# A change to a kernel

A Trainium2 kernel in Tile for eight cores. Each change is traced through the code before it is run; then its result is given, and at the end why.

## The inputs

From the reference program:

~~~python
D_MODEL = 1024
BATCH = 1
SEQ = 1024
DEPTH = 1
N_MIXERS = 3
CHUNK = 64
Q_BLOCK = 128
RMS_EPS = 1e-6
LN_EPS = 1e-5
CONV_WIDTH = D_MODEL
CONV_K = 31
FOX_HEAD_DIM = 64
FOX_HEADS = D_MODEL // FOX_HEAD_DIM
FOX_WIDTH = FOX_HEADS * FOX_HEAD_DIM
SSM_WIDTH = D_MODEL
SSM_GROUP = 16
SSM_GROUPS = SSM_WIDTH // SSM_GROUP
SSM_STATE = 64
DT_MIN = 1e-3
DT_MAX = 1e-1
N_CONV_LAYERS = len(range(0, DEPTH, N_MIXERS))
N_FOX_LAYERS = len(range(1, DEPTH, N_MIXERS))
N_SSM_LAYERS = len(range(2, DEPTH, N_MIXERS))
kernel_name = "interleaved_conv_fox_s5_trunk"
~~~

The reference program's inputs, by name, type and shape, before any split over the cores:

~~~text
x: bfloat16 [1, 1024, 1024]
norm_g: bfloat16 [1, 1024]
a_w_in: bfloat16 [1, 1024, 3072]
a_conv_w: bfloat16 [1, 31, 1024]
a_conv_b: bfloat16 [1, 1024]
a_ln_g: bfloat16 [1, 1024]
a_ln_b: bfloat16 [1, 1024]
a_w_out: bfloat16 [1, 1024, 1024]
b_w_in: bfloat16 [0, 1024, 4112]
b_f_bias: bfloat16 [0, 16]
b_q_norm: bfloat16 [0, 64]
b_k_norm: bfloat16 [0, 64]
b_w_out: bfloat16 [0, 1024, 1024]
c_w_in: bfloat16 [0, 1024, 2048]
c_log_dt: bfloat16 [0, 64]
c_a_re: bfloat16 [0, 64, 64]
c_a_im: bfloat16 [0, 64, 64]
c_b_re: bfloat16 [0, 64, 64, 16]
c_b_im: bfloat16 [0, 64, 64, 16]
c_c_re: bfloat16 [0, 64, 16, 64]
c_c_im: bfloat16 [0, 64, 16, 64]
c_d: bfloat16 [0, 1024]
c_w_glu: bfloat16 [0, 1024, 1024]
c_b_glu: bfloat16 [0, 1024]
c_w_out: bfloat16 [0, 1024, 1024]
~~~

## The kernel

This version passes the check below.

~~~python
from contextlib import ExitStack
import numpy as np
import ml_dtypes
import concourse.bass as bass
from concourse import mybir
from concourse.masks import make_identity
from concourse.libnrt import PhysicalAddress, logical_to_physical_core_id, get_dma_mask_from_physical
BF = mybir.dt.bfloat16
F32 = mybir.dt.float32
ACTF = mybir.ActivationFunctionType
ALU = mybir.AluOpType
ET = mybir.EngineType
SYNC_CLASS = mybir.DependencyClass.Sync
SYNC_REASON = mybir.DependencyReason.DATA
GROUP = [list(range(8))]
AXES = ("core_a", "core_b", "hbm")
D = 1024
KT = 8
TAPS = 31
PIECES = ((0,), (1,), (2,), (3,), (4,), (5,), (6,), (7,))
ND = 5
NT = 4 * TAPS
DEPTH = 6
QUARTERS = (0, 2, 1, 3)
PARTS = (64, 32, 32)
RMS_EPS = 1e-6
LN_EPS = 1e-5
def input_shard_spec():
    return {
        "a_conv_w": (None, None, AXES),
        "a_conv_b": (None, AXES),
    }
def const_table():
    sel = np.zeros((128, 2, 8 * ND), np.float32)
    for g in range(4):
        for tap in range(TAPS):
            for half in range(2):
                j = 30 - tap + g + 4 * half
                if j < 8 * ND:
                    sel[g * TAPS + tap, half, j] = 0.5
    chan = np.zeros((128, 16), np.float32)
    chan[np.arange(128), np.arange(128) % 16] = 1.0
    grp = np.zeros((128, 4), np.float32)
    for g in range(4):
        grp[g * TAPS:(g + 1) * TAPS, g] = 1.0
    rep = np.zeros((128, 128), np.float32)
    for g in range(4):
        rep[np.arange(TAPS), g * TAPS + np.arange(TAPS)] = 1.0
    pad = np.zeros((128, 256 - 148 - 16 * ND), np.float32)
    return np.concatenate([sel.reshape(128, -1), chan, grp, rep, pad], axis=1).astype(ml_dtypes.bfloat16)
def peers(arm):
    node = arm.node_id_4
    me = arm.logical % 8
    base = arm.logical - me
    src = logical_to_physical_core_id(arm.logical, node)
    res = []
    for r in range(8):
        d = logical_to_physical_core_id(base + r, node)
        res.append((PhysicalAddress.from_phys(d, node_id=node), get_dma_mask_from_physical(src, d)))
    return me, res
def near_far(res):
    near = [r for r in range(1, 8) if res[r][1] == 0xffff]
    return near, [r for r in range(1, 8) if r not in near]
def runs(ranks):
    spans = []
    for r in ranks:
        if spans and spans[-1][1] == r:
            spans[-1][1] = r + 1
        else:
            spans.append([r, r + 1])
    return spans
def kernel(tc, ins, outs):
    nc = tc.nc
    out = outs[0][0].rearrange("(s h) k -> s h k", h=8)
    x = ins["x"][0].rearrange("(s h) k -> h s k", h=8)
    w_in = ins["a_w_in"][0].rearrange("(kt k) n -> k kt n", k=128)
    w_out2 = ins["a_w_out"][0].rearrange("(b p h) n -> h p b n", p=128, h=2)
    w_out4 = ins["a_w_out"][0].rearrange("(b p h) n -> h p b n", p=128, h=4)
    PSUM = bass.MemoryType.PSUM
    ctab = nc.inline_tensor(const_table(), name="ctab")
    V, S, P, T = nc.vector, nc.scalar, nc.gpsimd, nc.tensor
    sync = nc.sync
    with ExitStack() as stack:
        p = stack.enter_context(tc.tile_pool(name="s", bufs=1))
        ps = stack.enter_context(tc.tile_pool(name="ps", bufs=1, space=PSUM))
        stack.enter_context(tc.manual_schedule(engines={ET.PE, ET.Activation, ET.DVE, ET.SP, ET.Pool}))
        def bank(i, name, shape, dt=F32):
            return ps.tile(shape, dt, tag=f"b{i}", name=name)
        def sb(name, shape, dt=BF):
            return p.tile(shape, dt, name=name)
        xo = sb("xo", [128, D])
        wab = [sb(f"wab{i}", [128, n, 2, 128]) for i, n in enumerate((4, 2, 2))]
        ws = [sb(f"ws{kt}", [128, 4, 2, 32]) for kt in range(KT)]
        wg = [sb(f"wg{i}", [128, D]) for i in range(KT)]
        wo = sb("wo", [128, 8, D])
        ct = sb("ct", [128, 256])
        par = sb("par", [8, 128])
        cw = sb("cw", [TAPS, 128])
        cbias = sb("cbias", [128, 128])
        lnb = sb("lnb", [128, D])
        lng = sb("lng", [128, D])
        V.memset(lnb[:], 0.0)
        identf = sb("identf", [128, 128], F32)
        make_identity(nc, identf[:])
        ident = sb("ident", [128, 128])
        V.tensor_copy(ident[:], identf[:])
        ident = ident[:]
        for arm in tc.SwitchCoreId([ET.SP], n=128):
            me = arm.logical % 8
            for i in range(2):
                sync.dma_start(out=xo[:, 512 * i:512 * i + 512], in_=x[me, :, 512 * i:512 * i + 512])
            for i, (k0, k1) in enumerate(((0, 4), (4, 6), (6, 8))):
                for a in range(2):
                    if (i, a) == (0, 1):
                        sync.dma_start(out=par[:], in_=ins["norm_g"][0].rearrange("(r c) -> r c", r=8))
                    sync.dma_start(out=wab[i][:, :, a, :], in_=w_in[:, k0:k1, a * D + me * 128:a * D + me * 128 + 128])
                if i == 0:
                    sync.dma_start(out=ct[:], in_=ctab[:, :])
                    sync.dma_start(out=cbias[:], in_=ins["a_conv_b"][0:1, :].broadcast_to([128, 128]))
        sync.dma_start(out=lnb[0:1, :], in_=ins["a_ln_b"][0:1, :])
        S.preload_act_table_set("silu_and_others")
        sel = ct[:, 0:16 * ND].rearrange("p (h j) -> p h j", h=2)
        chan = ct[:, 16 * ND:16 + 16 * ND]
        rep = ct[0:TAPS, 20 + 16 * ND:20 + 16 * ND + NT]
        hn = [sb(f"hn{i}", [128, 8, len(q), 128]) for i, q in enumerate(PIECES)]
        rall = sb("rall", [128, 8, 1], F32)
        recv = [sb(f"recv{i}", [128, 8, n]) for i, n in enumerate(PARTS)]
        G = sb("G", [128, 8, D])
        cc = stack.enter_context(tc.collective(replica_groups=GROUP, shared_outs=[t[:] for t in hn + recv + [rall, G]], sems=20))
        P.dma_start(out=cw[:], in_=ins["a_conv_w"][0])
        ones = sb("ones", [128, 128])
        V.memset(ones[:], 1.0)
        mhalf = sb("mhalf", [128, 1], F32)
        V.memset(mhalf[:], -0.5)
        uT = [sb(f"uT{o}", [128, 2, 132]) for o in range(4)]
        for o in range(4):
            V.memset(uT[o][:, :, 0:4], 0.0)
        bd = sb("bd", [128, KT, 12, 16])
        V.memset(bd[:, :, 0:4, :], 0.0)
        V.memset(bd[:, :, 8:12, :], 0.0)
        warm = bank(8, "warm", [128, 4, 128])
        def warm_up(n, dst=warm):
            for _ in range(n):
                T.matmul(dst[:, 0, :], lhsT=ident, rhs=ident, start=True, stop=True)
        warm_up(13)
        hnp = [sb(f"hno{i}", [128, n, 128]) for i, n in enumerate((1, 1, 2, 2, 2))]
        hno = [hnp[0][:, 0], hnp[1][:, 0]] + [hnp[kt // 2 + 1][:, kt % 2] for kt in range(2, 8)]
        xT = [bank(i + 1, f"xT{i}", [128, n, 128], BF) for i, n in enumerate((1, 1, 2, 2, 2))]
        for kt in range(KT):
            T.transpose(xT[kt if kt < 2 else kt // 2 + 1][:, 0 if kt < 2 else kt % 2, :], xo[:, kt * 128:(kt + 1) * 128], ident)
            if kt == 3:
                warm_up(1)
        for i in range(5):
            (V.tensor_copy if i % 2 else S.copy)(hnp[i][:], xT[i][:])
        def all_gather(i):
            inc = cc.remote_dma_broadcast_einops(
                hn[i][:].rearrange("k r t s -> k r (t s)"), hno[i],
                remote_sem=cc.sems[i], repeat="R P F -> S P R F")
            cc.wait_inc(cc.sems[i], inc, acquire=[hn[i][:]])
        for i in range(5):
            all_gather(i)
        parT = bank(6, "parT", [128, 8], BF)
        T.transpose(parT[:], par[:], ident[0:8, 0:8])
        prm = sb("prm", [128, 8], F32)
        V.tensor_copy(prm[:], parT[:])
        warm_up(7)
        ss = sb("ss", [128, 2], F32)
        sq = sb("sq", [128, D])
        V.scalar_tensor_tensor(out=sq[:, 512:], in0=xo[:, 512:], scalar=1.0 / D, in1=xo[:, 512:], op0=ALU.mult, op1=ALU.mult,
                               accum_out=ss[:, 1:2])
        def scale_w(kt):
            src = wab[max(kt // 2 - 1, 0)][:, kt if kt < 4 else kt % 2].rearrange("k a (j o) -> k o a j", o=4)
            if kt in (1, 3):
                V.tensor_scalar(out=ws[kt][:], in0=src, scalar1=prm[:, kt:kt + 1], scalar2=None, op0=ALU.mult)
            else:
                S.activation(out=ws[kt][:], in_=src, func=ACTF.Copy, scale=prm[:, kt:kt + 1])
        cwp = bank(7, "cwp", [128, 128])
        T.matmul(cwp[0:NT, :], lhsT=rep, rhs=cw[:], start=True, stop=True)
        cw4 = sb("cw4", [128, 128])
        for kt in range(2):
            scale_w(kt)
        S.copy(cw4[0:NT, :], cwp[0:NT, :])
        for kt in range(2, 4):
            scale_w(kt)
        grp = sb("grp", [128, 4], F32)
        V.tensor_copy(grp[:], ct[:, 16 + 16 * ND:20 + 16 * ND])
        for g in range(4):
            V.tensor_scalar(out=bd[0:NT, :, 4 + g, :].rearrange("p (o b) c -> p o b c", b=2),
                            in0=cw4[0:NT, :].rearrange("p (c b o) -> p o b c", b=2, o=4),
                            scalar1=grp[0:NT, g:g + 1], scalar2=None, op0=ALU.mult)
        S.activation(out=sq[:, 0:512], in_=xo[:, 0:512], func=ACTF.Square, scale=D ** -0.5, accum_out=ss[:, 0:1])
        rs = sb("rs", [128, 1], F32)
        V.tensor_scalar(out=rs[:], in0=ss[:, 0:1], scalar1=ss[:, 1:2], scalar2=RMS_EPS, op0=ALU.add, op1=ALU.add)
        rr = sb("rr", [128, 1], F32)
        P.tensor_tensor(out=rr[:], in0=rs[:], in1=mhalf[:], op=ALU.pow)
        z = [bank(1 + i, f"z{i}", [128, 8, 64]) for i in range(4)]
        def in_proj(i, os=range(4)):
            for t, kt in enumerate(PIECES[i]):
                for o in os:
                    for ph in range(8):
                        T.matmul(z[o][:, ph], lhsT=hn[i][:, ph, t, :], rhs=ws[kt][:, o].rearrange("k a j -> k (a j)"),
                                 start=(kt == 0 and ph == 0), stop=(kt == 7), skip_group_check=True)
        in_proj(0)
        inc = cc.remote_dma_broadcast_einops(rall[:].rearrange("p r o -> p r o"), rr[:], remote_sem=cc.sems[8], repeat="R P F -> S P R F")
        cc.wait_inc(cc.sems[8], inc, acquire=[rall[:]])
        rb = sb("rb", [128, 1])
        V.tensor_copy(rb[:], rr[:])
        for i in range(5, 8):
            all_gather(i)
        in_proj(1)
        tps = bank(5, "tps", [128, KT, 8 * ND])
        for b in range(KT):
            for half in range(2):
                T.matmul(tps[:, b, :], lhsT=bd[0:NT, b, 4 - 4 * half:12 - 4 * half].rearrange("p g c -> p (g c)"),
                         rhs=sel[0:NT, half, :], start=(b + half == 0), stop=(half == 1), skip_group_check=True)
        toep = sb("toep", [128, KT * ND, 8])
        V.tensor_copy(toep[:].rearrange("p a b -> p (a b)"), tps[:].rearrange("p a b -> p (a b)"))
        rqp = bank(6, "rqp", [128, 128])
        T.matmul(rqp[:], lhsT=rb[:].broadcast_to([128, 128]), rhs=ident, start=True, stop=True)
        rqb = sb("rqb", [128, 128])
        S.copy(rqb[:], rqp[:])
        hg = sb("hg", [128, KT, 128])
        def scale_own(kt):
            S.activation(out=hg[:, kt, :], in_=hno[kt], func=ACTF.Copy, scale=prm[:, kt:kt + 1])
        for kt in range(4):
            scale_own(kt)
        for kt in range(4, 8):
            scale_w(kt)
        for kt in range(4, 8):
            scale_own(kt)
        for i in range(2, 5):
            in_proj(i)
        W = [sb(f"W{o}", [128, 2 * ND, 16, 8]) for o in range(4)]
        gx = [sb(f"gx{i}", [128, 2, 128]) for i in range(4)]
        def build(eng, o):
            eng.tensor_tensor(out=W[o][:], in0=toep[:, 10 * o:10 * o + 10, None, :].broadcast_to([128, 10, 16, 8]),
                              in1=chan[:, None, :, None].broadcast_to([128, 10, 16, 8]), op=ALU.mult)
        def gate_rows(i):
            V.tensor_tensor(out=gx[i][:], in0=hg[:, 2 * i:2 * i + 2, :], in1=rqb[:, None, :].broadcast_to([128, 2, 128]), op=ALU.mult)
        build(V, 0)
        for t in [wg[i // 2][:, 512 * (i % 2):512 * (i % 2) + 1] for i in range(DEPTH)]:
            V.tensor_copy(t, W[0][:, 0, 0, 0:1])
        build(V, 2)
        build(P, 3)
        build(P, 1)
        for i in range(4):
            gate_rows(i)
        chain = []
        def load(**kw):
            i = sync.dma_start(**kw)
            if len(chain) >= DEPTH:
                tc.add_manual_dep(i.ins, chain[-DEPTH].ins.name, mybir.DependencyInfo(SYNC_CLASS, SYNC_REASON), reason="few loads in flight")
            chain.append(i)
        for i in range(KT):
            for h in range(2):
                load(out=wg[i][:, 512 * h:512 * h + 512], in_=w_in[:, i, 2 * D + 512 * h:2 * D + 512 * h + 512])
        load(out=lng[:], in_=ins["a_ln_g"][0:1, :].broadcast_to([128, D]))
        zr = [sb(f"zr{o}", [128, 8, 64]) for o in range(4)]
        th = [sb(f"th{o}", [128, 8, 32]) for o in range(4)]
        u = [sb(f"u{o}", [128, 8, 32]) for o in range(4)]
        send = [sb(f"send{i}", [128, 8, n]) for i, n in enumerate(PARTS)]
        sgT = [sb(f"sgT{i}", [128, n // 16, 128]) for i, n in enumerate(PARTS)]
        st = sb("st", [128, 3, 6], F32)
        mv = sb("mv", [128, 2], F32)
        y = [sb(f"y{n}", [128, 256]) for n in range(4)]
        def send_cols(i):
            inc = cc.remote_dma_broadcast_einops(recv[i][:], send[i][:], remote_sem=cc.sems[9 + i], rearrange="R P S F -> S P R F")
            cc.wait_inc(cc.sems[9 + i], inc, acquire=[recv[i][:]])
        zg = [bank(7, "zg0", [128, 4, 128]), bank(8, "zg1", [128, 2, 128])]
        first = (0, 4, 6, 8)
        def cols_of(ap, m):
            if m < 4:
                return ap.rearrange("k (b p h) -> k h b p", p=128, h=2)[:, 0, m]
            return ap.rearrange("k (b p h) -> k h b p", p=128, h=4)[:, 1 if m < 6 else 3, m % 2]
        def gate(kt, ms):
            for m in ms:
                i = 0 if m < 4 else 1 if m < 6 else 2
                T.matmul(zg[i][:, m - first[i], :], lhsT=cols_of(wg[kt][:], m), rhs=gx[kt // 2][:, kt % 2],
                         start=(kt == 0 and m == first[i]), stop=(kt == KT - 1), skip_group_check=True)
        def z_scale(o):
            V.tensor_tensor(out=zr[o][:], in0=z[o][:], in1=rall[:].broadcast_to([128, 8, 64]), op=ALU.mult)
            S.activation(out=th[o][:], in_=zr[o][:, :, 32:], func=ACTF.Tanh, scale=0.5)
        def glu(o):
            V.scalar_tensor_tensor(out=u[o][:], in0=th[o][:], scalar=1.0, in1=zr[o][:, :, 0:32], op0=ALU.add, op1=ALU.mult)
        def u_transpose(o, eng):
            pt = bank(5 + QUARTERS.index(o) % 2, f"pt{o}", [128, 2, 128], BF)
            for b in range(2):
                T.transpose(pt[:, b, :], u[o][:].rearrange("p h (c b) -> p (h c) b", b=2)[:, :, b], ident)
            eng(uT[o][:, :, 4:], pt[:])
        cv = [None] * 4
        def conv(o):
            cv[o] = bank(1 + o, f"cv{o}", [128, 2, 16, 8])
            for b in range(2):
                for d in range(ND):
                    T.matmul(cv[o][:, b].rearrange("p c h -> p (c h)"), lhsT=uT[o][:, b, 4 - d:132 - d],
                             rhs=W[o][:, b * ND + d].rearrange("p c h -> p (c h)"),
                             start=(b == 0 and d == 0), stop=(d == ND - 1), skip_group_check=True)
        def conv_out(o):
            if o % 2 == 0:
                dst = send[0][:].rearrange("p h (c b t) -> p t h c b", b=2, t=2)[:, o // 2]
            else:
                dst = send[1 + o // 2][:].rearrange("p h (c b) -> p h c b", b=2)
            return V.tensor_tensor(out=dst, in0=cv[o][:].rearrange("p b c h -> p h c b"),
                            in1=cbias[:].rearrange("p (c b o) -> p o c b", b=2, o=4)[:, o, None].broadcast_to([128, 8, 16, 2]), op=ALU.add)
        in_proj(5)
        for o in QUARTERS:
            in_proj(6, [o])
            in_proj(7, [o])
        a, b, c, d = QUARTERS
        z_scale(a)
        z_scale(b)
        glu(a)
        gate(0, range(6))
        gate(1, range(2))
        u_transpose(a, S.copy)
        z_scale(c)
        glu(b)
        gate(1, range(2, 6))
        gate(2, range(6))
        u_transpose(b, S.copy)
        z_scale(d)
        conv(a)
        glu(c)
        u_transpose(c, S.copy)
        conv(b)
        glu(d)
        conv_out(a)
        conv_out(b)
        send_cols(0)
        u_transpose(d, S.copy)
        conv(c)
        conv_out(c)
        send_cols(1)
        conv(d)
        last = conv_out(d)
        send_cols(2)
        chain[-DEPTH] = last
        late = []
        for n in range(4):
            cols = slice(n * 256, (n + 1) * 256)
            for m, src in ((0, w_out2[0, :, 0:2]), (2, w_out2[0, :, 2:4]), (4, w_out4[1]), (6, w_out4[3])):
                kw = dict(out=wo[:, m:m + 2, cols], in_=src[:, :, cols])
                if n == 3 and m > 0:
                    late.append(kw)
                else:
                    load(**kw)
        zg.append(bank(1, "zg2", [128, 2, 128]))
        nt = [bank(5, "nt0", [128, 4, 128]), bank(6, "nt1", [128, 2, 128]), bank(2, "nt2", [128, 2, 128])]
        for m in range(8):
            i = 0 if m < 4 else 1 if m < 6 else 2
            T.matmul(nt[i][:, m - first[i], :], lhsT=cols_of(lnb[:], m), rhs=ones[:],
                     start=(m == first[i]), stop=False, skip_group_check=True)
        for kt in range(3, KT):
            gate(kt, range(6))
        for kt in range(KT):
            gate(kt, range(6, 8))
        for i in range(3):
            S.activation(out=sgT[i][:], in_=zg[i][:], func=ACTF.Silu)
        for i in range(3):
            V.bn_stats(st[:, i, :], recv[i][:].rearrange("p r c -> p (r c)"))
            if i == 1:
                V.tensor_scalar(out=st[:, 0, 2:3], in0=st[:, 0, 2:3], scalar1=D * LN_EPS, scalar2=None, op0=ALU.add)
        V.bn_aggr(mv[:], st[:].rearrange("p a b -> p (a b)"))
        lr = sb("lr", [128, 1], F32)
        P.tensor_tensor(out=lr[:], in0=mv[:, 1:2], in1=mhalf[:], op=ALU.pow)
        xg = [sb(f"xg{i}", [128, 8 * n]) for i, n in enumerate(PARTS)]
        dl = sb("dl", [128, 128])
        sv = [sb(f"sv{i}", [128, n // 16, 128]) for i, n in enumerate(PARTS)]
        vT = [sb(f"vT{i}", [128, 2, 128]) for i in range(4)]
        yp = [[bank(3, "yp0a", [128, 128]), bank(4, "yp0b", [128, 128])]] + [[bank(b, f"yp{n}", [128, 256])] for n, b in ((1, 7), (2, 8), (3, 1))]
        gains = [lng[:].rearrange("p (i h) -> p h i", h=h)[:, o] for h, o in ((2, 0), (4, 1), (4, 3))]
        def out_proj(n):
            w = 256 // len(yp[n])
            for m in range(-1, 8):
                for i, t in enumerate(yp[n]):
                    c = slice(n * 256 + i * w, n * 256 + i * w + w)
                    T.matmul(t[:], lhsT=ident if m < 0 else vT[m // 2][:, m % 2, :], rhs=xo[:, c] if m < 0 else wo[:, m, c],
                             start=(m < 0), stop=(m == 7))
        for i in range(3):
            V.scalar_tensor_tensor(out=xg[i][:], in0=recv[i][:].rearrange("p r c -> p (r c)"), scalar=mv[:, 0:1], in1=gains[i],
                                   op0=ALU.subtract, op1=ALU.mult)
            if i == 0:
                V.tensor_scalar(out=dl[:], in0=ident, scalar1=lr[:], scalar2=None, op0=ALU.mult)
            for b in range(PARTS[i] // 16):
                T.matmul(nt[i][:, b, :], lhsT=xg[i][:, 128 * b:128 * b + 128], rhs=dl[:], start=False, stop=True, skip_group_check=True)
        for j, (i, b) in enumerate(((0, 0), (0, 2), (1, 0), (2, 0))):
            S.activation(out=sv[i][:, b:b + 2], in_=nt[i][:, b:b + 2], func=ACTF.Silu)
            V.tensor_tensor(out=vT[j][:], in0=sv[i][:, b:b + 2], in1=sgT[i][:, b:b + 2], op=ALU.mult)
        for n in range(4):
            if n == 3:
                for kw in late:
                    load(**kw)
            out_proj(n)
            for i, t in enumerate(yp[n]):
                w = 256 // len(yp[n])
                e = (S.copy if i else V.tensor_copy)(y[n][:, i * w:i * w + w], t[:])
            if n == 0:
                chain[-DEPTH] = e
        for arm in tc.SwitchCoreId([ET.Pool], n=128):
            me, res = peers(arm)
            dst, mask = res[0]
            near, far = near_far(res)
            for n in range(4):
                if me != 0:
                    cc.remote_dma(G[:, me, n * 256:(n + 1) * 256], y[n][:], remote_sem=cc.sems[(12 if mask == 0xffff else 16) + n],
                                  pid=dst.pnc, routing_id=dst.rid, dma_engine_mask=mask)
                else:
                    for grp_, sem in ((near, 12), (far, 16)):
                        cc.wait_inc(cc.sems[sem + n], sum(bin(res[r][1]).count("1") for r in grp_),
                                    acquire=[G[:, r, n * 256:(n + 1) * 256] for r in grp_])
        for arm in tc.SwitchCoreId([ET.SP, ET.Activation], n=128):
            me, res = peers(arm)
            if me == 0:
                near, far = near_far(res)
                for n in range(4):
                    S.dma_start(out=out[:, 0, n * 256:(n + 1) * 256], in_=y[n][:])
                for kind, n in ((1, 0), (2, 0), (1, 1), (2, 1), (1, 2), (2, 2), (1, 3), (2, 3)):
                    cols = slice(n * 256, (n + 1) * 256)
                    for a, b in runs(near if kind == 1 else far):
                        sync.dma_start(out=out[:, a:b, cols], in_=G[:, a:b, cols])
~~~

## The check

Each version is built for the chip and then run in the instruction-level simulator with its race detector on. The run must end, and the outputs must be finite and agree with the reference within bounds. A version can fail by a data race, a semaphore race, a deadlock, NaN or inf, wrong values, a read of memory that it has not written, or a refusal by the build. The simulator fills memory that was never written with NaN and refuses most reads of bytes that still belong to an earlier tile. Tile gives a tile its slot at its first write; tiles of one tag take their slots in the order in which the code first writes them, while other ready work may be reordered; a deadlock over slots is found when the kernel is built.

## Change 1, to the kernel above

~~~diff
--- before.py
+++ after.py
@@ -37,17 +37,14 @@
             for half in range(2):
                 j = 30 - tap + g + 4 * half
                 if j < 8 * ND:
-                    sel[g * TAPS + tap, half, j] = 0.5
+                    sel[g * TAPS + tap, half, j] = 1.0
     chan = np.zeros((128, 16), np.float32)
     chan[np.arange(128), np.arange(128) % 16] = 1.0
     grp = np.zeros((128, 4), np.float32)
     for g in range(4):
         grp[g * TAPS:(g + 1) * TAPS, g] = 1.0
-    rep = np.zeros((128, 128), np.float32)
-    for g in range(4):
-        rep[np.arange(TAPS), g * TAPS + np.arange(TAPS)] = 1.0
-    pad = np.zeros((128, 256 - 148 - 16 * ND), np.float32)
-    return np.concatenate([sel.reshape(128, -1), chan, grp, rep, pad], axis=1).astype(ml_dtypes.bfloat16)
+    pad = np.zeros((128, 256 - 20 - 16 * ND), np.float32)
+    return np.concatenate([sel.reshape(128, -1), chan, grp, pad], axis=1).astype(ml_dtypes.bfloat16)
 def peers(arm):
     node = arm.node_id_4
     me = arm.logical % 8
@@ -89,47 +86,48 @@
         def sb(name, shape, dt=BF):
             return p.tile(shape, dt, name=name)
         xo = sb("xo", [128, D])
-        wab = [sb(f"wab{i}", [128, n, 2, 128]) for i, n in enumerate((4, 2, 2))]
+        wab = [sb(f"wab{kt}", [128, 2, 128]) for kt in range(KT)]
         ws = [sb(f"ws{kt}", [128, 4, 2, 32]) for kt in range(KT)]
         wg = [sb(f"wg{i}", [128, D]) for i in range(KT)]
         wo = sb("wo", [128, 8, D])
         ct = sb("ct", [128, 256])
         par = sb("par", [8, 128])
-        cw = sb("cw", [TAPS, 128])
+        cw4 = sb("cw4", [128, 128])
         cbias = sb("cbias", [128, 128])
-        lnb = sb("lnb", [128, D])
+        lnp = sb("lnp", [128, D])
+        rowsel = sb("rowsel", [128, 2, 128])
         lng = sb("lng", [128, D])
-        V.memset(lnb[:], 0.0)
+        V.memset(lnp[:], 0.0)
         identf = sb("identf", [128, 128], F32)
         make_identity(nc, identf[:])
         ident = sb("ident", [128, 128])
         V.tensor_copy(ident[:], identf[:])
         ident = ident[:]
+        V.memset(rowsel[:], 0.0)
+        V.memset(rowsel[0:1, 0, :], 1.0)
+        V.memset(rowsel[32:33, 1, :], 1.0)
         for arm in tc.SwitchCoreId([ET.SP], n=128):
             me = arm.logical % 8
-            for i in range(2):
-                sync.dma_start(out=xo[:, 512 * i:512 * i + 512], in_=x[me, :, 512 * i:512 * i + 512])
-            for i, (k0, k1) in enumerate(((0, 4), (4, 6), (6, 8))):
-                for a in range(2):
-                    if (i, a) == (0, 1):
-                        sync.dma_start(out=par[:], in_=ins["norm_g"][0].rearrange("(r c) -> r c", r=8))
-                    sync.dma_start(out=wab[i][:, :, a, :], in_=w_in[:, k0:k1, a * D + me * 128:a * D + me * 128 + 128])
-                if i == 0:
+            sync.dma_start(out=xo[:, 0:256], in_=x[me, :, 0:256])
+            sync.dma_start(out=xo[:, 256:], in_=x[me, :, 256:])
+            for kt in range(KT):
+                sync.dma_start(out=wab[kt][:], in_=w_in[:, kt, 0:2 * D].rearrange("k (a d) -> k a d", a=2)[:, :, me * 128:me * 128 + 128])
+                if kt == 0:
+                    sync.dma_start(out=par[:], in_=ins["norm_g"][0].rearrange("(r c) -> r c", r=8))
+                elif kt == 1:
+                    sync.dma_start(out=lnp[0:1, :], in_=ins["a_ln_b"][0:1, :])
+                    sync.dma_start(out=lnp[32:33, :], in_=ins["a_ln_g"][0:1, :])
                     sync.dma_start(out=ct[:], in_=ctab[:, :])
-                    sync.dma_start(out=cbias[:], in_=ins["a_conv_b"][0:1, :].broadcast_to([128, 128]))
-        sync.dma_start(out=lnb[0:1, :], in_=ins["a_ln_b"][0:1, :])
-        S.preload_act_table_set("silu_and_others")
+            sync.dma_start(out=cbias[:], in_=ins["a_conv_b"][0:1, :].broadcast_to([128, 128]))
+        S.preload_act_table_set("sigmoid_and_others")
         sel = ct[:, 0:16 * ND].rearrange("p (h j) -> p h j", h=2)
         chan = ct[:, 16 * ND:16 + 16 * ND]
-        rep = ct[0:TAPS, 20 + 16 * ND:20 + 16 * ND + NT]
         hn = [sb(f"hn{i}", [128, 8, len(q), 128]) for i, q in enumerate(PIECES)]
         rall = sb("rall", [128, 8, 1], F32)
         recv = [sb(f"recv{i}", [128, 8, n]) for i, n in enumerate(PARTS)]
         G = sb("G", [128, 8, D])
         cc = stack.enter_context(tc.collective(replica_groups=GROUP, shared_outs=[t[:] for t in hn + recv + [rall, G]], sems=20))
-        P.dma_start(out=cw[:], in_=ins["a_conv_w"][0])
-        ones = sb("ones", [128, 128])
-        V.memset(ones[:], 1.0)
+        P.dma_start(out=cw4[0:NT, :].rearrange("(g t) c -> g t c", g=4), in_=ins["a_conv_w"][0:1].broadcast_to([4, TAPS, 128]))
         mhalf = sb("mhalf", [128, 1], F32)
         V.memset(mhalf[:], -0.5)
         uT = [sb(f"uT{o}", [128, 2, 132]) for o in range(4)]
@@ -138,14 +136,18 @@
         bd = sb("bd", [128, KT, 12, 16])
         V.memset(bd[:, :, 0:4, :], 0.0)
         V.memset(bd[:, :, 8:12, :], 0.0)
-        warm = bank(8, "warm", [128, 4, 128])
+        def cols_of(ap, m):
+            if m < 4:
+                return ap.rearrange("k (b p h) -> k h b p", p=128, h=2)[:, 0, m]
+            return ap.rearrange("k (b p h) -> k h b p", p=128, h=4)[:, 1 if m < 6 else 3, m % 2]
+        warm = bank(7, "warm", [128, 1, 128])
         def warm_up(n, dst=warm):
             for _ in range(n):
                 T.matmul(dst[:, 0, :], lhsT=ident, rhs=ident, start=True, stop=True)
         warm_up(13)
         hnp = [sb(f"hno{i}", [128, n, 128]) for i, n in enumerate((1, 1, 2, 2, 2))]
         hno = [hnp[0][:, 0], hnp[1][:, 0]] + [hnp[kt // 2 + 1][:, kt % 2] for kt in range(2, 8)]
-        xT = [bank(i + 1, f"xT{i}", [128, n, 128], BF) for i, n in enumerate((1, 1, 2, 2, 2))]
+        xT = [bank(t, f"xT{i}", [128, n, 128], BF) for i, (t, n) in enumerate(((0, 1), (1, 1), (2, 2), (3, 2), (5, 2)))]
         for kt in range(KT):
             T.transpose(xT[kt if kt < 2 else kt // 2 + 1][:, 0 if kt < 2 else kt % 2, :], xo[:, kt * 128:(kt + 1) * 128], ident)
             if kt == 3:
@@ -163,23 +165,26 @@
         T.transpose(parT[:], par[:], ident[0:8, 0:8])
         prm = sb("prm", [128, 8], F32)
         V.tensor_copy(prm[:], parT[:])
-        warm_up(7)
+        warm_up(3)
+        nt = [bank(4 + i, f"nt{i}", [128, 4, 128]) for i in range(2)]
+        for m in range(8):
+            T.matmul(nt[m // 4][:, m % 4, :], lhsT=cols_of(lnp[:], m), rhs=rowsel[:, 0, :],
+                     start=(m % 4 == 0), stop=False, skip_group_check=True)
+        lgp = [bank(6 + i, f"lgp{i}", [128, 512]) for i in range(2)]
+        for i in range(2):
+            T.matmul(lgp[i][:], lhsT=rowsel[:, 1, :], rhs=lnp[:, 512 * i:512 * i + 512], start=True, stop=True)
         ss = sb("ss", [128, 2], F32)
         sq = sb("sq", [128, D])
         V.scalar_tensor_tensor(out=sq[:, 512:], in0=xo[:, 512:], scalar=1.0 / D, in1=xo[:, 512:], op0=ALU.mult, op1=ALU.mult,
                                accum_out=ss[:, 1:2])
         def scale_w(kt):
-            src = wab[max(kt // 2 - 1, 0)][:, kt if kt < 4 else kt % 2].rearrange("k a (j o) -> k o a j", o=4)
+            src = wab[kt][:].rearrange("k a (j o) -> k o a j", o=4)
             if kt in (1, 3):
                 V.tensor_scalar(out=ws[kt][:], in0=src, scalar1=prm[:, kt:kt + 1], scalar2=None, op0=ALU.mult)
             else:
                 S.activation(out=ws[kt][:], in_=src, func=ACTF.Copy, scale=prm[:, kt:kt + 1])
-        cwp = bank(7, "cwp", [128, 128])
-        T.matmul(cwp[0:NT, :], lhsT=rep, rhs=cw[:], start=True, stop=True)
-        cw4 = sb("cw4", [128, 128])
         for kt in range(2):
             scale_w(kt)
-        S.copy(cw4[0:NT, :], cwp[0:NT, :])
         for kt in range(2, 4):
             scale_w(kt)
         grp = sb("grp", [128, 4], F32)
@@ -188,12 +193,14 @@
             V.tensor_scalar(out=bd[0:NT, :, 4 + g, :].rearrange("p (o b) c -> p o b c", b=2),
                             in0=cw4[0:NT, :].rearrange("p (c b o) -> p o b c", b=2, o=4),
                             scalar1=grp[0:NT, g:g + 1], scalar2=None, op0=ALU.mult)
+        for i in range(2):
+            S.copy(lng[:, 512 * i:512 * i + 512], lgp[i][:])
         S.activation(out=sq[:, 0:512], in_=xo[:, 0:512], func=ACTF.Square, scale=D ** -0.5, accum_out=ss[:, 0:1])
         rs = sb("rs", [128, 1], F32)
         V.tensor_scalar(out=rs[:], in0=ss[:, 0:1], scalar1=ss[:, 1:2], scalar2=RMS_EPS, op0=ALU.add, op1=ALU.add)
         rr = sb("rr", [128, 1], F32)
         P.tensor_tensor(out=rr[:], in0=rs[:], in1=mhalf[:], op=ALU.pow)
-        z = [bank(1 + i, f"z{i}", [128, 8, 64]) for i in range(4)]
+        z = [bank(i, f"z{i}", [128, 8, 64]) for i in range(4)]
         def in_proj(i, os=range(4)):
             for t, kt in enumerate(PIECES[i]):
                 for o in os:
@@ -208,14 +215,14 @@
         for i in range(5, 8):
             all_gather(i)
         in_proj(1)
-        tps = bank(5, "tps", [128, KT, 8 * ND])
+        tps = bank(6, "tps", [128, KT, 8 * ND])
         for b in range(KT):
             for half in range(2):
                 T.matmul(tps[:, b, :], lhsT=bd[0:NT, b, 4 - 4 * half:12 - 4 * half].rearrange("p g c -> p (g c)"),
                          rhs=sel[0:NT, half, :], start=(b + half == 0), stop=(half == 1), skip_group_check=True)
         toep = sb("toep", [128, KT * ND, 8])
         V.tensor_copy(toep[:].rearrange("p a b -> p (a b)"), tps[:].rearrange("p a b -> p (a b)"))
-        rqp = bank(6, "rqp", [128, 128])
+        rqp = bank(7, "rqp", [128, 128])
         T.matmul(rqp[:], lhsT=rb[:].broadcast_to([128, 128]), rhs=ident, start=True, stop=True)
         rqb = sb("rqb", [128, 128])
         S.copy(rqb[:], rqp[:])
@@ -254,42 +261,38 @@
         for i in range(KT):
             for h in range(2):
                 load(out=wg[i][:, 512 * h:512 * h + 512], in_=w_in[:, i, 2 * D + 512 * h:2 * D + 512 * h + 512])
-        load(out=lng[:], in_=ins["a_ln_g"][0:1, :].broadcast_to([128, D]))
         zr = [sb(f"zr{o}", [128, 8, 64]) for o in range(4)]
         th = [sb(f"th{o}", [128, 8, 32]) for o in range(4)]
         u = [sb(f"u{o}", [128, 8, 32]) for o in range(4)]
         send = [sb(f"send{i}", [128, 8, n]) for i, n in enumerate(PARTS)]
-        sgT = [sb(f"sgT{i}", [128, n // 16, 128]) for i, n in enumerate(PARTS)]
+        sgT = [sb(f"sgT{i}", [128, 4, 128]) for i in range(2)]
         st = sb("st", [128, 3, 6], F32)
         mv = sb("mv", [128, 2], F32)
         y = [sb(f"y{n}", [128, 256]) for n in range(4)]
         def send_cols(i):
             inc = cc.remote_dma_broadcast_einops(recv[i][:], send[i][:], remote_sem=cc.sems[9 + i], rearrange="R P S F -> S P R F")
             cc.wait_inc(cc.sems[9 + i], inc, acquire=[recv[i][:]])
-        zg = [bank(7, "zg0", [128, 4, 128]), bank(8, "zg1", [128, 2, 128])]
-        first = (0, 4, 6, 8)
-        def cols_of(ap, m):
-            if m < 4:
-                return ap.rearrange("k (b p h) -> k h b p", p=128, h=2)[:, 0, m]
-            return ap.rearrange("k (b p h) -> k h b p", p=128, h=4)[:, 1 if m < 6 else 3, m % 2]
+        zg = [bank(6 + i, f"zg{i}", [128, 4, 128]) for i in range(2)]
         def gate(kt, ms):
             for m in ms:
-                i = 0 if m < 4 else 1 if m < 6 else 2
-                T.matmul(zg[i][:, m - first[i], :], lhsT=cols_of(wg[kt][:], m), rhs=gx[kt // 2][:, kt % 2],
-                         start=(kt == 0 and m == first[i]), stop=(kt == KT - 1), skip_group_check=True)
+                T.matmul(zg[m // 4][:, m % 4, :], lhsT=cols_of(wg[kt][:], m), rhs=gx[kt // 2][:, kt % 2],
+                         start=(kt == 0 and m % 4 == 0), stop=(kt == KT - 1), skip_group_check=True)
         def z_scale(o):
             V.tensor_tensor(out=zr[o][:], in0=z[o][:], in1=rall[:].broadcast_to([128, 8, 64]), op=ALU.mult)
-            S.activation(out=th[o][:], in_=zr[o][:, :, 32:], func=ACTF.Tanh, scale=0.5)
+            S.activation(out=th[o][:], in_=zr[o][:, :, 32:], func=ACTF.Sigmoid)
         def glu(o):
-            V.scalar_tensor_tensor(out=u[o][:], in0=th[o][:], scalar=1.0, in1=zr[o][:, :, 0:32], op0=ALU.add, op1=ALU.mult)
-        def u_transpose(o, eng):
-            pt = bank(5 + QUARTERS.index(o) % 2, f"pt{o}", [128, 2, 128], BF)
+            V.tensor_tensor(out=u[o][:], in0=th[o][:], in1=zr[o][:, :, 0:32], op=ALU.mult)
+        cvp = [None] * 4
+        def u_transpose(o):
+            cvp[o] = bank(o, f"cv{o}", [128, 4, 128])
+            pt = cvp[o][:, 2:4]
             for b in range(2):
-                T.transpose(pt[:, b, :], u[o][:].rearrange("p h (c b) -> p (h c) b", b=2)[:, :, b], ident)
-            eng(uT[o][:, :, 4:], pt[:])
+                T.matmul(pt[:, b, :], lhsT=u[o][:].rearrange("p h (c b) -> p (h c) b", b=2)[:, :, b], rhs=ident,
+                         start=(b == 0), stop=True, skip_group_check=True)
+            S.copy(uT[o][:, :, 4:], pt)
         cv = [None] * 4
         def conv(o):
-            cv[o] = bank(1 + o, f"cv{o}", [128, 2, 16, 8])
+            cv[o] = cvp[o][:, 0:2].rearrange("p b (c h) -> p b c h", h=8)
             for b in range(2):
                 for d in range(ND):
                     T.matmul(cv[o][:, b].rearrange("p c h -> p (c h)"), lhsT=uT[o][:, b, 4 - d:132 - d],
@@ -300,7 +303,7 @@
                 dst = send[0][:].rearrange("p h (c b t) -> p t h c b", b=2, t=2)[:, o // 2]
             else:
                 dst = send[1 + o // 2][:].rearrange("p h (c b) -> p h c b", b=2)
-            return V.tensor_tensor(out=dst, in0=cv[o][:].rearrange("p b c h -> p h c b"),
+            return V.tensor_tensor(out=dst, in0=cv[o].rearrange("p b c h -> p h c b"),
                             in1=cbias[:].rearrange("p (c b o) -> p o c b", b=2, o=4)[:, o, None].broadcast_to([128, 8, 16, 2]), op=ALU.add)
         in_proj(5)
         for o in QUARTERS:
@@ -310,30 +313,29 @@
         z_scale(a)
         z_scale(b)
         glu(a)
+        u_transpose(a)
+        z_scale(c)
+        glu(b)
         gate(0, range(6))
         gate(1, range(2))
-        u_transpose(a, S.copy)
-        z_scale(c)
-        glu(b)
-        gate(1, range(2, 6))
-        gate(2, range(6))
-        u_transpose(b, S.copy)
+        u_transpose(b)
         z_scale(d)
         conv(a)
         glu(c)
-        u_transpose(c, S.copy)
+        u_transpose(c)
         conv(b)
         glu(d)
         conv_out(a)
+        u_transpose(d)
         conv_out(b)
         send_cols(0)
-        u_transpose(d, S.copy)
         conv(c)
         conv_out(c)
         send_cols(1)
         conv(d)
         last = conv_out(d)
         send_cols(2)
+        S.preload_act_table_set("silu_and_others")
         chain[-DEPTH] = last
         late = []
         for n in range(4):
@@ -344,18 +346,17 @@
                     late.append(kw)
                 else:
                     load(**kw)
-        zg.append(bank(1, "zg2", [128, 2, 128]))
-        nt = [bank(5, "nt0", [128, 4, 128]), bank(6, "nt1", [128, 2, 128]), bank(2, "nt2", [128, 2, 128])]
-        for m in range(8):
-            i = 0 if m < 4 else 1 if m < 6 else 2
-            T.matmul(nt[i][:, m - first[i], :], lhsT=cols_of(lnb[:], m), rhs=ones[:],
-                     start=(m == first[i]), stop=False, skip_group_check=True)
-        for kt in range(3, KT):
+        gate(1, range(2, 6))
+        for kt in range(2, 6):
             gate(kt, range(6))
-        for kt in range(KT):
-            gate(kt, range(6, 8))
-        for i in range(3):
-            S.activation(out=sgT[i][:], in_=zg[i][:], func=ACTF.Silu)
+        for i in range(2):
+            for kt in range(6, KT):
+                gate(kt, (2 * i, 2 * i + 1))
+        S.activation(out=sgT[0][:], in_=zg[0][:], func=ACTF.Silu)
+        for i in range(2, 4):
+            for kt in range(6 if i < 3 else 0, KT):
+                gate(kt, (2 * i, 2 * i + 1))
+        S.activation(out=sgT[1][:], in_=zg[1][:], func=ACTF.Silu)
         for i in range(3):
             V.bn_stats(st[:, i, :], recv[i][:].rearrange("p r c -> p (r c)"))
             if i == 1:
@@ -365,9 +366,9 @@
         P.tensor_tensor(out=lr[:], in0=mv[:, 1:2], in1=mhalf[:], op=ALU.pow)
         xg = [sb(f"xg{i}", [128, 8 * n]) for i, n in enumerate(PARTS)]
         dl = sb("dl", [128, 128])
-        sv = [sb(f"sv{i}", [128, n // 16, 128]) for i, n in enumerate(PARTS)]
+        sv = [sb(f"sv{i}", [128, 2, 128]) for i in range(4)]
         vT = [sb(f"vT{i}", [128, 2, 128]) for i in range(4)]
-        yp = [[bank(3, "yp0a", [128, 128]), bank(4, "yp0b", [128, 128])]] + [[bank(b, f"yp{n}", [128, 256])] for n, b in ((1, 7), (2, 8), (3, 1))]
+        yp = [[bank(0, "yp0a", [128, 128]), bank(1, "yp0b", [128, 128])]] + [[bank(b, f"yp{n}", [128, 256])] for n, b in ((1, 2), (2, 3), (3, 6))]
         gains = [lng[:].rearrange("p (i h) -> p h i", h=h)[:, o] for h, o in ((2, 0), (4, 1), (4, 3))]
         def out_proj(n):
             w = 256 // len(yp[n])
@@ -376,26 +377,32 @@
                     c = slice(n * 256 + i * w, n * 256 + i * w + w)
                     T.matmul(t[:], lhsT=ident if m < 0 else vT[m // 2][:, m % 2, :], rhs=xo[:, c] if m < 0 else wo[:, m, c],
                              start=(m < 0), stop=(m == 7))
+        first = (0, 4, 6)
         for i in range(3):
             V.scalar_tensor_tensor(out=xg[i][:], in0=recv[i][:].rearrange("p r c -> p (r c)"), scalar=mv[:, 0:1], in1=gains[i],
                                    op0=ALU.subtract, op1=ALU.mult)
             if i == 0:
                 V.tensor_scalar(out=dl[:], in0=ident, scalar1=lr[:], scalar2=None, op0=ALU.mult)
             for b in range(PARTS[i] // 16):
-                T.matmul(nt[i][:, b, :], lhsT=xg[i][:, 128 * b:128 * b + 128], rhs=dl[:], start=False, stop=True, skip_group_check=True)
-        for j, (i, b) in enumerate(((0, 0), (0, 2), (1, 0), (2, 0))):
-            S.activation(out=sv[i][:, b:b + 2], in_=nt[i][:, b:b + 2], func=ACTF.Silu)
-            V.tensor_tensor(out=vT[j][:], in0=sv[i][:, b:b + 2], in1=sgT[i][:, b:b + 2], op=ALU.mult)
+                m = first[i] + b
+                T.matmul(nt[m // 4][:, m % 4, :], lhsT=xg[i][:, 128 * b:128 * b + 128], rhs=dl[:], start=False, stop=True, skip_group_check=True)
+        for j in range(4):
+            S.activation(out=sv[j][:], in_=nt[j // 2][:, 2 * (j % 2):2 * (j % 2) + 2], func=ACTF.Silu)
+            V.tensor_tensor(out=vT[j][:], in0=sv[j][:], in1=sgT[j // 2][:, 2 * (j % 2):2 * (j % 2) + 2], op=ALU.mult)
         for n in range(4):
             if n == 3:
-                for kw in late:
-                    load(**kw)
+                for arm in tc.SwitchCoreId([ET.SP, ET.Activation], n=128):
+                    if arm.logical % 8 == 0:
+                        S.dma_start(out=out[:, 0, 0:256], in_=y[0][:])
+                    for kw in late:
+                        i = S.dma_start(**kw)
+                        tc.add_manual_dep(i.ins, copied.ins.name, mybir.DependencyInfo(SYNC_CLASS, SYNC_REASON), reason="after the first quarter")
             out_proj(n)
             for i, t in enumerate(yp[n]):
                 w = 256 // len(yp[n])
                 e = (S.copy if i else V.tensor_copy)(y[n][:, i * w:i * w + w], t[:])
             if n == 0:
-                chain[-DEPTH] = e
+                copied = e
         for arm in tc.SwitchCoreId([ET.Pool], n=128):
             me, res = peers(arm)
             dst, mask = res[0]
@@ -412,7 +419,7 @@
             me, res = peers(arm)
             if me == 0:
                 near, far = near_far(res)
-                for n in range(4):
+                for n in range(1, 4):
                     S.dma_start(out=out[:, 0, n * 256:(n + 1) * 256], in_=y[n][:])
                 for kind, n in ((1, 0), (2, 0), (1, 1), (2, 1), (1, 2), (2, 2), (1, 3), (2, 3)):
                     cols = slice(n * 256, (n + 1) * 256)
~~~

### Trace

1. The hunks, in order.
- `const_table`: `sel` values become 1.0, `rep` goes, and `pad` becomes 256 - 20 - 80 = 156 columns.
- Tiles: `wab` becomes eight tiles, `cw4` becomes a DMA target, `lnb` becomes `lnp`, and `rowsel` is new.
- Loads: `xo` is split at 256, `wab` is loaded per kt, and `lnp` rows 0 and 32 are loaded inside the SP switch.
- The table preload is now sigmoid first and silu later.
- `cw4` is filled by a Pool broadcast DMA. `cw`, `ones`, `cwp` and its copy go.
- Banks are renumbered b0..b7. `nt0`/`nt1` move early to b4/b5, and `lgp0`/`lgp1` take b6/b7.
- `lng` is now copied from `lgp`, and its load in `chain` goes.
- `zg` and `sgT` become two tiles of four slots each.
- GLU uses Sigmoid. `u_transpose` becomes a matmul into the upper half of the cv bank.
- The gate order is changed. `sv` is per j, and the late loads and the first output store move into an Activation switch.

2. The factor of one half. Before, `th` was tanh(z/2) and `u` was (th + 1) * zr, which is 2 * sigmoid * zr, halved by 0.5 in `sel`. Now `u = th*zr` with `ACTF.Sigmoid`, and `sel` holds 1.0. The products agree. The table width is 80 + 16 + 4 + 156 = 256, matching `ct`, and `chan` (80..95) and `grp` (96..99) keep their offsets.

3. PSUM tags, each a chain on one bank.
- b0: xT0, z0, cv0, yp0a.
- b1: xT1, z1, cv1, yp0b.
- b2: xT2, z2, cv2, yp1.
- b3: xT3, z3, cv3, yp2.
- b4: nt0.
- b5: xT4, nt1.
- b6: parT, lgp0, tps, zg0, yp3.
- b7: warm, lgp1, rqp, zg1.

Eight tags of one bank each fill PSUM exactly. Could a first write wait for a reader queued behind it? lgp0 needs `V.tensor_copy(prm[:], parT[:])`, which waits only on the parT transpose. lgp1 follows the last `warm_up(3)`. tps needs `S.copy(lng..., lgp[0])`, queued on S before Square with nothing on it that needs tps. nt1 needs the fifth xT copy. zg0 needs the `toep` copy, zg1 the `rqb` copy, yp3 the first `sgT` activation. All those readers depend only on earlier PE work, so no cycle forms.

4. The `nt` seed. `lnp` is zeroed, then row 0 receives b and row 32 receives g. `rowsel[:,0,:]` is one only on row 0, so `cols_of(lnp, m)` against it gives b for every token. Row 32 contributes g * 0. For m = 0 and m = 4 `start` clears the bank's bits, and m = 1..3 and 5..7 find clear bits and overwrite. Nothing else uses b4 or b5 afterwards, so the later `start=False` matmuls add. For `lgp`, `rowsel[:,1,:]` picks row 32, giving g on all 128 partitions in 512 columns, one bank each. The memset of `rowsel[32:33]` starts on a quadrant.

5. Readers of `nt`. m = first[i] + b gives 0..3, then 4, 5, then 6, 7. All eight matmuls are issued before the first Silu over `nt`, and Tile serialises a bank between engines. j = 2 reads nt1 slots 0, 1 and j = 3 reads 2, 3. `sgT[j//2]` uses the same slots and `vT[j]` holds m = 2j, 2j+1, as out_proj expects.

6. Gates. Does each m get all eight kt?
- kt 0: m 0..5.
- kt 1: m 0, 1, then 2..5.
- kt 2..5: m 0..5.
- kt 6, 7: pairs i = 0, 1, 2.
- i = 3: kt 0..7 for m 6, 7.

Every pair is covered once. `start` falls on m = 0 and m = 4 at kt 0. For m = 6 at kt 0 the flag is false, but m = 4's start cleared the whole zg1 bank and nothing wrote columns 6, 7 since, so the write overwrites. sgT0 reads zg0 while PE writes zg1: two different banks.

7. The cv bank shared with the transpose. `pt` is slots 2, 3. b = 0 starts and clears, and b = 1 meets clear bits. `S.copy(uT[o][:, :, 4:], pt)` reads [128,2,128] in fp32. Then conv's first matmul has `start` on the same bank. Can it hit S's read? Its `lhsT=uT[o]` needs that copy finished, so no. Per the Trainium skill's PSUM page a start clears bits and not data, so the bits of slots 0, 1 are clear at b = 1, d = 0 and it overwrites. `conv_out` reads `cv[o]`, now already an AP, with one PSUM input.

8. Order through the GLU. V runs z_scale 0, z_scale 2, glu 0, z_scale 1, glu 2, z_scale 3, glu 1, glu 3, conv_out 0, conv_out 2. PE runs t0, gates, t2, conv 0, t1, conv 2, t3, conv 1, conv 3. t3 needs glu 3, which V reaches before `conv_out(a)`. S runs sigmoid 0, 2, copy 0, sigmoid 1, copy 2, sigmoid 3, copy 1, copy 3. Each entry waits on something earlier in the other queues. The silu preload sits after every sigmoid.

9. Loads. `chain` now has 16 entries, so `chain[-DEPTH] = last` replaces entry 10 and the next load depends on `last`. `late` holds three loads, m = 2, 4, 6 at n = 3. They are issued on S after the n = 0 copies, and `copied` is the S copy of yp0b, set at n = 0 and read at n = 3. Does out_proj(3) on PE see the data? It reads `wo[:, m, 768:1024]`, so Tile waits for those DMAs in every arm. The arm for core 0 has one more DMA than the others. Tile generates the semaphores over that switch, and the join is not printed. `y[0]` is stored only after both copies. Its `out` columns 0..255 at h = 0 are excluded from the last `y` store loop by `range(1, 4)`.

10. The `cw4` DMA. The target is `cw4[0:NT, :].rearrange("(g t) c -> g t c", g=4)`: dims of 31 rows x 4, one row x 31, 128 elements. The source repeats [31,128] with step 0. The DMA page warns that an SBUF-side pattern whose non-leading dim steps whole partitions builds and then mis-addresses on the chip. If the pattern reached the engine like that, rows 1..30 would stay unwritten and `bd` would read NaN or unwritten bytes. The two partition dims are adjacent and in order, so this side's step sequence is a plain walk of 124 rows, unlike the cited `(k p) f -> p k f`. The zero-step source keeps the pair from merging on its side, though. The lowering and the simulator's reading are not in the printed lines. By the flat index the 124 rows are exactly those `bd` reads. This stays the main open risk.

11. Names and shapes. `rep`, `cw`, `ones`, `lnb` and `cwp` have no remaining uses. `wab[kt]` is [128,2,128] from `w_in[:, kt, 0:2*D]` split by a, then the core's 128 columns, the same data as before. `scale_w` reads it with the same view. Sixteen new `rowsel`-size lines of SBUF are offset by the removed tiles, so space does not grow materially.

12. Weighing. The arithmetic, bank chains, flags and queue orders all close. Two places remain: the partition-split destination of `cw4`, and the unequal arms of the mid-kernel Activation switch. The first is the riskiest new access, closed only by the flat reading in which `(g t)` covers rows 0..123. If it fails, unwritten or misplaced bytes would be met first, at the `bd` reads. The forecast is a pass, with clear doubt at that DMA.

Verdict before the run: it passes the check (chance of passing: 64 in 100).

### Result

The version read memory that it had not written, or went out of bounds.

~~~text
concourse.bass_interp.WorkerFailure: Worker process crashed during simulation: 1 (exit code 1), 2 (exit code 1), 3 (exit code 1), 4 (exit code 1), 5 (exit code 1), 6 (exit code 1), 7 (exit code 1), 8 (exit code 1)
Worker 1 raised ValueError: cw4_130: access pattern [[3968, 4], [1, 3968]] at element offset 0, with 2-byte elements, spans bytes [0, 7936) of each partition, counted from the tensor's first byte there, but the tensor's bytes there are [0, 256). On trn2 a run past the end does not wrap into the next partition: it lands on whatever is allocated after the tensor in the same one. Keep the access inside the tensor, or allocate one tensor that covers the whole range
(The other workers' errors are in this exception's `raised`, and on stderr.)
~~~

## Trying a fix

Worker 1 reports `cw4` with pattern `[[3968, 4], [1, 3968]]`. In the changed `P.dma_start(out=cw4[0:NT, :].rearrange("(g t) c -> g t c", g=4), ...)`, a row has 128 elements, so g steps 31 * 128 = 3968, and t and c merge into one run of 3968. Only the leading dimension selects partitions; the run stays inside one, spanning 7936 bytes of a 256-byte row. Step 10 raised this pattern but excused it because the flat walk covers 124 rows; that reading does not hold here. A repair must fill rows 31 * g to 31 * g + 30 through a leading partition dimension. Four DMAs, one per copy, do so and keep the removal of `rep` and `cwp`. No other printed SBUF rearrangement in the kernel splits the partition dimension.

~~~diff
--- before.py
+++ after.py
@@ -128,5 +128,6 @@
         G = sb("G", [128, 8, D])
         cc = stack.enter_context(tc.collective(replica_groups=GROUP, shared_outs=[t[:] for t in hn + recv + [rall, G]], sems=20))
-        P.dma_start(out=cw4[0:NT, :].rearrange("(g t) c -> g t c", g=4), in_=ins["a_conv_w"][0:1].broadcast_to([4, TAPS, 128]))
+        for g in range(4):
+            P.dma_start(out=cw4[g * TAPS:(g + 1) * TAPS, :], in_=ins["a_conv_w"][0])
         mhalf = sb("mhalf", [128, 1], F32)
         V.memset(mhalf[:], -0.5)
~~~

Each destination is now 31 partitions of 128 elements, 256 bytes in each partition, and the four together write rows 0 to 123, all that the `bd` build reads. The source is the one the passing kernel used. No tile is added; three more Pool DMAs are issued, on disjoint rows. The remaining doubt is a fault the early crash hid, chiefly in the unequal arms of the Activation switch or in the shared cv banks. Chance of passing: 79 in 100.

The patched version passed the check.

The run confirms that four plain DMAs cure the refused access, and that no later fault shows in the check; the version was not run on a chip. What is given up is the single broadcast load: Pool issues four, each reading the same source rows, while the removal of `rep`, `cw` and `cwp` stands. No order is added, and the code shows no other place to mend.

## Why change 1 failed

The rule that decides the case is on the Trainium skill's DMA page: the DGE takes the partition from dim 0 only and applies later steps inside that partition's row. Whether the split dims are adjacent and in order plays no part in it, so a walk that is plain by flat index still runs past the end of the tensor's row in its partition at the first step of t.

Before the change the kernel kept clear of the rule. `P.dma_start(out=cw[:], ...)` wrote a tile of `[TAPS, 128]` with its partition axis whole, and the matmul with `rep` made the four copies across partitions.

A chip would be harmed too: the page has it as measured on trn2 that such a DMA builds, runs and puts data in unrelated SBUF bytes. It exempts a destination walked through a DGE shape register, which is not shown here. This DMA itself was not run on a chip.

The trace in hindsight. Step 10 reached the right line and cited the right warning, then set it aside as "a plain walk of 124 rows". That is flat indexing, which the rule excludes. Multiplying 31 rows by the 256 bytes of one row would have shown the overrun before the run. The step was right that the lowering is not printed, but it did not need it: the `rearrange`, the shape of `cw4` and the cited warning decide the case.

Step 10's fallback, rows left unwritten and NaN at `bd`, which step 12 repeats, was not the first failure; the access itself was refused. Its "rows 1..30" is also too few: with dim 0 stepping 31 rows, only partitions 0, 31, 62 and 93 are addressed, so the other 120 of the 124 rows would get no data.

Step 12's other doubt, the unequal arms of the Activation switch, did not fail: the patched version keeps that switch and passes.

Step 11 dismisses space with "Sixteen new `rowsel`-size lines", a figure that matches nothing: `rowsel` is one tile of 512 bytes per partition. Step 7 says that the bits of slots 0 and 1 are clear at b = 1, d = 0; the b = 0 matmuls have set those of slot 0 by then, and of the two only slot 1, which b = 1 writes, has clear bits. Its conclusion that this matmul overwrites holds.

To carry over. When a change gives a DMA a view of an SBUF tile that splits the partition axis, multiply out the later dims in bytes and compare with one partition's row; adjacent split dims are no excuse. Leave the partition axis of the SBUF side whole, and put the repeat on the DRAM source or in separate DMAs.
